# Stage order in the software-pipelined loops of the dilated attention and the bidirectional mLSTM

A Trainium2 kernel in Tile, reviewed for correctness before it was run.

## The reference

~~~python
import math
import jax
import jax.numpy as jnp
from jax import lax
import numpy as np
D_MODEL = 1024
BATCH = 1
SEQ = 1024
DEPTH = 2
MIX_W = 256
N_BRANCH = 4
GM_CHUNK = 128
GM_GROUPS = 4
GM_GD = MIX_W // GM_GROUPS
ATT_HEADS = 4
ATT_HD = MIX_W // ATT_HEADS
DIL_PATTERNS = ((128, 1), (512, 4), (2048, 16))
ATT_BLOCK = 64
REL_BUCKETS = 32
REL_MAX_DIST = 1024
ML_HEADS = 4
ML_HD = MIX_W // ML_HEADS
ML_CHUNK = 64
ML_CONV = 3
POOL_WINDOWS = (2, 4, 8, 16)
POOL_GD = MIX_W // len(POOL_WINDOWS)
N_EXPERTS = 16
EXPERT_FF = 1024
EC_FACTOR = 2
DEEPNORM_ALPHA = (2 * DEPTH) ** 0.25
DEEPNORM_BETA = (8 * DEPTH) ** -0.25
LN_EPS = 1e-5
IN_SIZES = (MIX_W, MIX_W,
            3 * MIX_W,
            4 * MIX_W,
            2 * ML_HEADS, 2 * ML_HEADS,
            MIX_W,
            N_BRANCH * D_MODEL)
N_IN = 10 * MIX_W + 4 * ML_HEADS + N_BRANCH * D_MODEL
kernel_name = 'hybrid_gated_mixers_ec_moe_encoder'
def _standardize(x):
    xf = x.astype(jnp.float32)
    mu = jnp.mean(xf, axis=-1, keepdims=True)
    var = jnp.mean(jnp.square(xf - mu), axis=-1, keepdims=True)
    return (xf - mu) * lax.rsqrt(var + LN_EPS)
def layer_norm(x, g, b):
    return (_standardize(x) * g + b).astype(x.dtype)
def gmlp_spatial_gate(u, v, ln_g, ws, bs):
    B, S, _ = u.shape
    vn = (_standardize(v) * ln_g).astype(v.dtype)
    vc = vn.reshape(B, S // GM_CHUNK, GM_CHUNK, GM_GROUPS, GM_GD)
    mixed = jnp.einsum('gpq,bcqgd->bcpgd', ws, vc) + jnp.transpose(bs)[None, None, :, :, None]
    return u * mixed.reshape(B, S, MIX_W)
def t5_bucket(rel):
    half = REL_BUCKETS // 2
    max_exact = half // 2
    ret = jnp.where(rel > 0, half, 0)
    n = jnp.abs(rel)
    nf = jnp.maximum(n, 1).astype(jnp.float32)
    large = max_exact + (jnp.log(nf / max_exact) / math.log(REL_MAX_DIST / max_exact)
                         * (half - max_exact)).astype(jnp.int32)
    large = jnp.minimum(large, half - 1)
    return ret + jnp.where(n < max_exact, n, large)
def dilated_window_attention(q, k, v, rel_bias, window, dil):
    B, S, H, Dh = q.shape
    side = (window // 2) // dil
    L = S // dil
    nb = -(-L // ATT_BLOCK)
    Lp = nb * ATT_BLOCK
    def to_blocks(t):
        t = t.reshape(B, L, dil, H, Dh).transpose(0, 2, 3, 1, 4)
        t = jnp.pad(t, ((0, 0), (0, 0), (0, 0), (0, Lp - L), (0, 0)))
        return t.reshape(B, dil, H, nb, ATT_BLOCK, Dh)
    def band(t):
        tp = jnp.pad(t, ((0, 0), (0, 0), (0, 0), (1, 1), (0, 0), (0, 0)))
        return jnp.concatenate([tp[:, :, :, :-2], tp[:, :, :, 1:-1], tp[:, :, :, 2:]], axis=4)
    qb = to_blocks(q)
    kw = band(to_blocks(k))
    vw = band(to_blocks(v))
    rel_local = jnp.arange(3 * ATT_BLOCK)[None, :] - ATT_BLOCK - jnp.arange(ATT_BLOCK)[:, None]
    bias = jnp.transpose(rel_bias[t5_bucket(dil * rel_local)], (2, 0, 1))
    kpos = (jnp.arange(nb)[:, None] - 1) * ATT_BLOCK + jnp.arange(3 * ATT_BLOCK)[None, :]
    valid = (jnp.abs(rel_local) <= side)[None] & ((kpos >= 0) & (kpos < L))[:, None, :]
    logits = (jnp.einsum('brhnqd,brhnkd->brhnqk', qb, kw).astype(jnp.float32) * ATT_HD ** -0.5
              + bias[:, None].astype(jnp.float32))
    logits = jnp.where(valid, logits, -1e30)
    lse = jax.nn.logsumexp(logits, axis=-1)
    p = jnp.exp(logits - lse[..., None])
    o = jnp.einsum('brhnqk,brhnkd->brhnqd', p.astype(v.dtype), vw)
    o = o.reshape(B, dil, H, Lp, Dh)[:, :, :, :L].transpose(0, 3, 1, 2, 4).reshape(B, S, H, Dh)
    lse = lse.reshape(B, dil, H, Lp)[..., :L].transpose(0, 3, 1, 2).reshape(B, S, H)
    return o, lse
def dilated_mixture_attention(q, k, v, rel_bias):
    outs, lses = [], []
    for window, dil in DIL_PATTERNS:
        o, l = dilated_window_attention(q, k, v, rel_bias, window, dil)
        outs.append(o)
        lses.append(l)
    wts = jax.nn.softmax(jnp.stack(lses, axis=0), axis=0)
    return jnp.einsum('pbsh,pbshd->bshd', wts.astype(q.dtype), jnp.stack(outs, axis=0))
def depthwise_conv(x, w):
    K, C = w.shape
    pad = K // 2
    return lax.conv_general_dilated(x, w[:, None, :], window_strides=(1,),
                                    padding=[(pad, K - 1 - pad)],
                                    dimension_numbers=('NWC', 'WIO', 'NWC'),
                                    feature_group_count=C)
def mlstm_scan(q, k, v, li, lf):
    B, H, S, Dh = q.shape
    nc = S // ML_CHUNK
    def chunks(t):
        return jnp.moveaxis(t.reshape(B, H, nc, ML_CHUNK, *t.shape[3:]), 2, 0)
    tri = jnp.tril(jnp.ones((ML_CHUNK, ML_CHUNK), dtype=bool))
    def step(carry, inp):
        C, n, m = carry
        qc, kc, vc, lic, lfc = inp
        b = jnp.cumsum(lfc, axis=-1)
        D = jnp.where(tri, b[..., :, None] - b[..., None, :] + lic[..., None, :], -jnp.inf)
        m_inter = b + m[..., None]
        m_t = jnp.maximum(jnp.max(D, axis=-1), m_inter)
        inter_w = jnp.exp(m_inter - m_t)
        s = jnp.einsum('bhtd,bhsd->bhts', qc, kc) * jnp.exp(D - m_t[..., None])
        num = (jnp.einsum('bhts,bhsd->bhtd', s, vc)
               + inter_w[..., None] * jnp.einsum('bhvk,bhtk->bhtv', C, qc))
        den = jnp.sum(s, axis=-1) + inter_w * jnp.einsum('bhk,bhtk->bht', n, qc)
        h = num / jnp.maximum(jnp.abs(den), jnp.exp(-m_t))[..., None]
        g = b[..., -1]
        w_s = g[..., None] - b + lic
        m_new = jnp.maximum(g + m, jnp.max(w_s, axis=-1))
        decay = jnp.exp(g + m - m_new)
        ws = jnp.exp(w_s - m_new[..., None])
        C = decay[..., None, None] * C + jnp.einsum('bhs,bhsv,bhsk->bhvk', ws, vc, kc)
        n = decay[..., None] * n + jnp.einsum('bhs,bhsk->bhk', ws, kc)
        return (C, n, m_new), h
    init = (jnp.zeros((B, H, Dh, Dh), jnp.float32), jnp.zeros((B, H, Dh), jnp.float32),
            jnp.zeros((B, H), jnp.float32))
    _, hs = lax.scan(step, init, (chunks(q), chunks(k), chunks(v), chunks(li), chunks(lf)))
    return jnp.moveaxis(hs, 0, 2).reshape(B, H, S, Dh)
def bidirectional_mlstm(q, k, v, li, lf):
    flip = lambda t: jnp.flip(t, axis=2)
    fwd = mlstm_scan(q, k, v, li[0], lf[0])
    bwd = flip(mlstm_scan(flip(q), flip(k), flip(v), flip(li[1]), flip(lf[1])))
    return fwd + bwd
def head_norm(h, g):
    B, H, S, Dh = h.shape
    mu = jnp.mean(h, axis=-1, keepdims=True)
    var = jnp.mean(jnp.square(h - mu), axis=-1, keepdims=True)
    hn = (h - mu) * lax.rsqrt(var + LN_EPS)
    return hn.transpose(0, 2, 1, 3).reshape(B, S, H * Dh) * g
def pool_mixer(xd, pool_w, pool_scale):
    B, S, _ = xd.shape
    xg = xd.reshape(B, S, len(POOL_WINDOWS), POOL_GD).astype(jnp.float32)
    cs = jnp.pad(jnp.cumsum(xg, axis=1), ((0, 0), (1, 0), (0, 0), (0, 0)))
    pos = jnp.arange(S)
    outs = []
    for gi, win in enumerate(POOL_WINDOWS):
        lo = jnp.clip(pos - win // 2, 0, S)
        hi = jnp.clip(pos + win // 2, 0, S)
        cg = cs[:, :, gi]
        mean = (cg[:, hi] - cg[:, lo]) / (hi - lo).astype(jnp.float32)[None, :, None]
        outs.append(mean - xg[:, :, gi])
    pooled = jnp.stack(outs, axis=2).astype(xd.dtype)
    mixed = jnp.einsum('bsgi,gio->bsgo', pooled, pool_w)
    return mixed.reshape(B, S, MIX_W) * pool_scale
def mixer_sublayer(x, w_in, b_in, gm_ln_g, gm_ws, gm_bs, rel_bias, ml_conv, ml_fbias,
                   ml_norm_g, pool_w, pool_scale, w_branch, w_out):
    B, S, _ = x.shape
    h = jnp.einsum('bsd,dn->bsn', x, w_in) + b_in
    split_points = np.cumsum(IN_SIZES)[:-1].tolist()
    a_u, a_v, b_qkv, c_qkvo, c_ig, c_fg, d_x, gate_raw = jnp.split(h, split_points, axis=-1)
    y_a = gmlp_spatial_gate(jax.nn.gelu(a_u), jax.nn.gelu(a_v), gm_ln_g, gm_ws, gm_bs)
    qkv = b_qkv.reshape(B, S, 3, ATT_HEADS, ATT_HD)
    y_b = dilated_mixture_attention(qkv[:, :, 0], qkv[:, :, 1], qkv[:, :, 2], rel_bias)
    y_b = y_b.reshape(B, S, MIX_W)
    c_qk = jax.nn.silu(depthwise_conv(c_qkvo[..., :2 * MIX_W], ml_conv))
    heads = lambda t: t.reshape(B, S, ML_HEADS, ML_HD).transpose(0, 2, 1, 3).astype(jnp.float32)
    c_q = heads(c_qk[..., :MIX_W])
    c_k = heads(c_qk[..., MIX_W:]) * ML_HD ** -0.5
    c_v = heads(c_qkvo[..., 2 * MIX_W:3 * MIX_W])
    c_o = c_qkvo[..., 3 * MIX_W:]
    li = c_ig.reshape(B, S, 2, ML_HEADS).astype(jnp.float32).transpose(2, 0, 3, 1)
    lf = jax.nn.log_sigmoid(c_fg.reshape(B, S, 2, ML_HEADS).astype(jnp.float32)
                            + ml_fbias).transpose(2, 0, 3, 1)
    y_c = head_norm(bidirectional_mlstm(c_q, c_k, c_v, li, lf), ml_norm_g)
    y_c = (jax.nn.sigmoid(c_o.astype(jnp.float32)) * y_c).astype(x.dtype)
    y_d = pool_mixer(d_x, pool_w, pool_scale)
    ys = jnp.stack([y_a, y_b.astype(x.dtype), y_c, y_d.astype(x.dtype)], axis=2)
    proj = jnp.einsum('bsnc,ncd->bsnd', ys, w_branch)
    gates = jax.nn.sigmoid(gate_raw.reshape(B, S, N_BRANCH, D_MODEL))
    merged = jnp.einsum('bsnd,bsnd->bsd', gates, proj)
    return jnp.einsum('bsd,de->bse', merged, w_out)
def expert_choice_ffn(x, w_router, w1, w3, w2):
    B, T, D = x.shape
    cap = EC_FACTOR * T // N_EXPERTS
    aff = jax.nn.softmax(jnp.einsum('btd,de->bte', x, w_router).astype(jnp.float32), axis=-1)
    gate, idx = lax.top_k(jnp.swapaxes(aff, 1, 2), cap)
    xs = jax.vmap(lambda xb, ib: xb[ib])(x, idx)
    hid = jax.nn.silu(jnp.einsum('becd,edf->becf', xs, w1)) * jnp.einsum('becd,edf->becf', xs, w3)
    ye = jnp.einsum('becf,efd->becd', hid, w2) * gate[..., None].astype(x.dtype)
    scatter = lambda yb, ib: jnp.zeros((T, D), yb.dtype).at[ib.reshape(-1)].add(yb.reshape(-1, D))
    return jax.vmap(scatter)(ye, idx)
def setup_inputs(seed: int = 0) -> dict:
    key = jax.random.key(seed)
    ks = jax.random.split(key, 24)
    nrm = lambda k, shape, scale: jax.random.normal(k, shape, jnp.float32) * scale
    L = DEPTH
    return {
        'x': nrm(ks[0], (BATCH, SEQ, D_MODEL), 1.0),
        'w_in': nrm(ks[1], (L, D_MODEL, N_IN), D_MODEL ** -0.5),
        'b_in': nrm(ks[2], (L, N_IN), 0.02),
        'gm_ln_g': 1.0 + nrm(ks[3], (L, MIX_W), 0.02),
        'gm_ws': nrm(ks[4], (L, GM_GROUPS, GM_CHUNK, GM_CHUNK), GM_CHUNK ** -0.5),
        'gm_bs': 1.0 + nrm(ks[5], (L, GM_GROUPS, GM_CHUNK), 0.02),
        'rel_bias': nrm(ks[6], (REL_BUCKETS, ATT_HEADS), 0.3),
        'ml_conv': nrm(ks[7], (L, ML_CONV, 2 * MIX_W), ML_CONV ** -0.5),
        'ml_fbias': jnp.linspace(3.0, 6.0, ML_HEADS, dtype=jnp.float32) + nrm(ks[8], (L, 2, ML_HEADS), 0.1),
        'ml_norm_g': 1.0 + nrm(ks[9], (L, MIX_W), 0.02),
        'pool_w': nrm(ks[10], (L, len(POOL_WINDOWS), POOL_GD, POOL_GD), POOL_GD ** -0.5),
        'pool_scale': 1.0 + nrm(ks[11], (L, MIX_W), 0.02),
        'w_branch': nrm(ks[12], (L, N_BRANCH, MIX_W, D_MODEL), MIX_W ** -0.5),
        'w_out': nrm(ks[13], (L, D_MODEL, D_MODEL), D_MODEL ** -0.5 * DEEPNORM_BETA),
        'ln1_g': 1.0 + nrm(ks[14], (L, D_MODEL), 0.02),
        'ln1_b': nrm(ks[15], (L, D_MODEL), 0.02),
        'w_router': nrm(ks[16], (L, D_MODEL, N_EXPERTS), D_MODEL ** -0.5),
        'w_e1': nrm(ks[17], (L, N_EXPERTS, D_MODEL, EXPERT_FF), D_MODEL ** -0.5),
        'w_e3': nrm(ks[18], (L, N_EXPERTS, D_MODEL, EXPERT_FF), D_MODEL ** -0.5),
        'w_e2': nrm(ks[19], (L, N_EXPERTS, EXPERT_FF, D_MODEL), EXPERT_FF ** -0.5 * DEEPNORM_BETA),
        'ln2_g': 1.0 + nrm(ks[20], (L, D_MODEL), 0.02),
        'ln2_b': nrm(ks[21], (L, D_MODEL), 0.02),
    }
def reference(x, w_in, b_in, gm_ln_g, gm_ws, gm_bs, rel_bias, ml_conv, ml_fbias, ml_norm_g,
              pool_w, pool_scale, w_branch, w_out, ln1_g, ln1_b, w_router, w_e1, w_e3, w_e2,
              ln2_g, ln2_b):
    for l in range(DEPTH):
        mix = mixer_sublayer(x, w_in[l], b_in[l], gm_ln_g[l], gm_ws[l], gm_bs[l], rel_bias,
                             ml_conv[l], ml_fbias[l], ml_norm_g[l], pool_w[l], pool_scale[l],
                             w_branch[l], w_out[l])
        x = layer_norm(DEEPNORM_ALPHA * x + mix, ln1_g[l], ln1_b[l])
        ffn = expert_choice_ffn(x, w_router[l], w_e1[l], w_e3[l], w_e2[l])
        x = layer_norm(DEEPNORM_ALPHA * x + ffn, ln2_g[l], ln2_b[l])
    return x
_first_inputs = setup_inputs
def setup_inputs(seed=0):
    import zlib
    import numpy as np
    out = dict(_first_inputs(seed))
    spreads = {}
    factors = {'gm_ln_g': 8.0, 'gm_bs': 8.0, 'rel_bias': 6.208, 'ml_norm_g': 8.0, 'pool_scale': 8.0}
    for name, (base, spread) in spreads.items():
        noise = np.random.default_rng([zlib.crc32(name.encode()), seed]).standard_normal(out[name].shape)
        drawn = base * np.exp(spread * noise) if base else spread * noise
        out[name] = jnp.asarray(drawn.astype(out[name].dtype))
    for name, factor in factors.items():
        out[name] = (out[name] * factor).astype(out[name].dtype)
    return out
_narrow_inputs = setup_inputs
def setup_inputs(seed=0):
    out = dict(_narrow_inputs(seed))
    wider = {'gm_ln_g': 4.68, 'gm_bs': 4.07, 'ml_norm_g': 5.0, 'pool_scale': 3.13}
    for name, times in wider.items():
        mean = out[name].mean()
        out[name] = (mean + times * (out[name] - mean)).astype(out[name].dtype)
    return out
_drawn_inputs = setup_inputs
def setup_inputs(seed=0):
    import zlib
    import numpy as np
    out = dict(_drawn_inputs(seed))
    spreads = {}
    factors = {}
    for name, (base, spread) in spreads.items():
        noise = np.random.default_rng([zlib.crc32(name.encode()), seed]).standard_normal(out[name].shape)
        drawn = base * np.exp(spread * noise) if base else spread * noise
        out[name] = jnp.asarray(drawn.astype(out[name].dtype))
    for name, factor in factors.items():
        out[name] = (out[name] * factor).astype(out[name].dtype)
    return out
~~~

## The kernel before

This version passed the check below.

Parts that the change does not touch are left out, as marked.

~~~python
import math
from contextlib import ExitStack
import numpy as np
import concourse.bass as bass
import concourse.tile as tile
from concourse import mybir
from concourse._compat import with_exitstack
F32 = mybir.dt.float32
F32R = mybir.dt.float32r
BF = mybir.dt.bfloat16
I32 = mybir.dt.int32
AF = mybir.ActivationFunctionType
OP = mybir.AluOpType
AX = mybir.AxisListType
DEPTH = 2
S = 1024
D = 1024
MW = 256
NE = 16
CAP = 128
N_IN = 6672
ALPHA = float((2 * DEPTH) ** 0.25)
EPS = 1e-5
NEG = -1e30
RTW = 896
# ... lines 26 to 36 left out
C_ID, C_MF, C_MB, C_J, C_P, C_INV, C_EDGE = 0, 128, 256, 384, 392, 393, 395
NCONST = C_EDGE + 32
WHOLE_K = 3
# ... lines 40 to 126 left out
def tile_encoder_trunk(ctx: ExitStack, tc: tile.TileContext, I, out, dbg=None, depth=DEPTH):
    nc = tc.nc
    sp = ctx.enter_context(tc.tile_pool(name="slots", bufs=45))
    io = ctx.enter_context(tc.tile_pool(name="io", bufs=1))
    hp_ = ctx.enter_context(tc.tile_pool(name="half", bufs=3))
    cp = ctx.enter_context(tc.tile_pool(name="const", bufs=1))
    sm = ctx.enter_context(tc.tile_pool(name="small", bufs=2))
    ps = ctx.enter_context(tc.tile_pool(name="psum", bufs=8, space=bass.MemoryType.PSUM))
    dp = ctx.enter_context(tc.tile_pool(name="dram", bufs=1, space=bass.MemoryType.DRAM))
    ctx.enter_context(tc.manual_schedule())
    def slot(shape, dtype=F32, name="s"):
        return sp.tile(shape, dtype, tag="S", name=name)
    def half(shape, dtype=F32, name="h"):
        return hp_.tile(shape, dtype, tag="H", name=name)
    def bank(name="pt"):
        return ps.tile([128, 512], F32, tag="P", name=name)
    def dram(shape, name):
        return dp.tile(shape, F32, name=name)
    W = Weights(nc, slot)
    cst = cp.tile([128, NCONST], F32, name="cst")
# ... lines 147 to 149 left out
    ones = cp.tile([128, 128], F32, name="ones")
    nc.gpsimd.memset(ones, 1.0)
    mhalf = cp.tile([128, 32], F32, name="mhalf")
    nc.gpsimd.memset(mhalf, -0.5)
    tri_b = cp.tile([128, 128], BF, name="tri_b")
    iota_b = cp.tile([128, 128], BF, name="iota_b")
    ones_b = cp.tile([128, 128], BF, name="ones_b")
    nc.gpsimd.memset(ones_b, 1.0)
    aux = cp.tile([128, 8, NE, 5], BF, name="aux")
    pw_bd = cp.tile([128, 2, 128], F32, name="pw_bd")
# ... lines 160 to 167 left out
    def toeplitz():
        t5 = slot([33, RTW], F32, "t5")
        nc.gpsimd.dma_start(t5, I["t5"])
        rb = cp.tile([33, 4], F32, name="rb")
# ... lines 172 to 185 left out
    RT = dram([4, 128, RTW], "RT")
    GD = [dram([4, 8, 128, S], f"GD{l}") for l in range(depth)]
    YT = [[dram([2, 128, S], f"YT{l}_{n}") for n in range(4)] for l in range(depth)]
    VD = [dram([S, MW], f"VD{l}") for l in range(depth)]
    QK = [[dram([128, 2, S], f"QK{l}_{i}") for i in range(2)] for l in range(depth)]
    CO = [dram([128, 8, MW], f"CO{l}") for l in range(depth)]
    RD = [dram([16, 2, 2, 128], f"RD{l}") for l in range(depth)]
    AN = [dram([S, 8], f"AN{l}") for l in range(depth)]
    BN = [dram([S, 8], f"BN{l}") for l in range(depth)]
    X1 = [dram([S, D], f"X1{l}") for l in range(depth)]
    XA = [dram([S, D], f"XA{l}") for l in range(depth)]
    XN = [dram([S, D], f"XN{l}") for l in range(depth)]
# ... lines 198 to 201 left out
    P_ORDER = ["av", "au", "bv", "cv", "co", "cq", "ck", "dx", "bq", "bk"]
    FORM_B = {"cq", "ck", "dx", "bq", "bk"}
    BR = [0, 3, 2, 1]
# ... lines 205 to 277 left out
    def layer_vectors(l, BB=None, early=False):
        b = I["b_in"]
        if BB is None:
            BB = slot([128, 784], F32, "BB")
# ... lines 282 to 284 left out
        BC = slot([128, 512], F32, "BC")
        RV = slot([76, 128], F32, "RV")
# ... lines 287 to 302 left out
        GB = cp.tile([128, 520], F32, name="GB")
# ... lines 304 to 309 left out
        wr = cp.tile([128, 8, NE], F32, name="wr")
        nc.sync.dma_start(wr, I["w_router"][l].rearrange("(k p) e -> p k e", p=128))
        return dict(BB=BB, BC=BC, GB=GB, RV=RV, wsr=wsr, wr=wr)
    def late_vectors(L):
# ... lines 314 to 316 left out
        CV = cp.tile([128, 76], F32, name="CV")
        nc.vector.tensor_copy(CV, p[:, 0:76])
        CVh = cp.tile([128, 32], F32, name="CVh")
# ... lines 320 to 346 left out
    def ln_stats(z, eps):
        st = sm.tile([128, 2, 6], F32, name="st")
# ... lines 349 to 351 left out
    def ln_mv(st, eps):
        mv = sm.tile([128, 4], F32, name="mv", bufs=4)
# ... lines 354 to 384 left out
    def gmlp(l, L, T):
        u, v = T.pop("u"), T.pop("v")
        st = sm.tile([128, 8, 6], F32, name="gst", bufs=1)
        mv = sm.tile([128, 8, 2], F32, name="gmv", bufs=1)
# ... lines 389 to 393 left out
        ve = sm.tile([128, 8, 2], F32, name="gve", bufs=1)
# ... lines 395 to 420 left out
    def poolmix(l, L, T):
        X2 = T.pop("dx")
        CV = L["CV"]
        yt = pair([128, S], "yd")
        for ct in range(2):
            X = X2[ct]
            A, B = slot([128, 1040], F32, "pa"), slot([128, 1040], F32, "pb")
# ... lines 428 to 430 left out
            nc.vector.tensor_tensor(B[r0:, 2:1039], A[r0:, 1:1038], A[r0:, 3:1040], op=OP.add)
            yield
            if ct == 1:
                nc.vector.tensor_tensor(A[:, 4:1037], B[:, 2:1035], B[:, 6:1039], op=OP.add)
                yield
                nc.vector.tensor_tensor(B[64:, 8:1033], A[64:, 4:1029], A[64:, 12:1037], op=OP.add)
                yield
            C = slot([128, S], F32, "pc")
            for hh, src in ((0, A), (1, B)):
                r = slice(64 * hh, 64 * hh + 64)
                s = src[r, 8:1032]
                nc.vector.scalar_tensor_tensor(C[r], s, cst[r, C_INV + ct:C_INV + ct + 1], X[r, 8:1032],
                                               op0=OP.mult, op1=OP.subtract)
                for e0, t0 in ((0, 0), (8, S - 8)):
                    es = slice(C_EDGE + 16 * ct + e0, C_EDGE + 16 * ct + e0 + 8)
                    nc.vector.tensor_tensor(C[r, t0:t0 + 8], s[:, t0:t0 + 8], cst[r, es], op=OP.mult)
                    nc.vector.tensor_tensor(C[r, t0:t0 + 8], C[r, t0:t0 + 8], X[r, 8 + t0:16 + t0], op=OP.subtract)
                yield
            for hf in range(2):
                p = bank("pp")
                nc.tensor.matmul(p, pw_bd[:, ct, :], C[:, 512 * hf:512 * hf + 512], start=True, stop=True)
                nc.scalar.activation(yt[ct][:, 512 * hf:512 * hf + 512], p, AF.Copy, scale=CV[:, 42 + ct:43 + ct])
                yield
        store_y(l, 3, yt)
    def attention(l, L, T):
        qT, kT = T.pop("bq"), T.pop("bk")
        vd = VD[l]
        def rows(r0, ap):
            return bass.AP(tensor=vd.tensor, offset=vd.offset + r0 * MW, ap=ap)
        VA = pair([128, 4, MW], "VA")
        nc.gpsimd.dma_start(VA[0][:, 1:4, :], rows(64, [[MW, 128], [128 * MW, 3], [1, MW]]))
        nc.gpsimd.dma_start(VA[0][64:128, 0, :], rows(0, [[MW, 64], [1, MW]]))
        nc.gpsimd.dma_start(VA[0][0:64, 0, :], rows(960, [[MW, 64], [1, MW]]))
        nc.gpsimd.dma_start(VA[1], rows(448, [[MW, 128], [128 * MW, 4], [1, MW]]))
        biasA = slot([128, 4, 256], F32, "biasA")
        for h in range(4):
            toep(biasA[:, h, :], h, 0, 256)
        OT = [pair([128, S], f"OT{i}") for i in range(2)]
        MS = sm.tile([128, 16, 4, 2], F32, name="MS", tag="u1", bufs=1)
        VB, biasB = [], []
        yield
        st = {}
        def late():
            VB.extend(pair([128, 4, MW], "VB"))
            for kt in range(2):
                nc.gpsimd.dma_start(VB[kt], rows(512 * kt, [[4 * MW, 128], [1, 4 * MW]]))
            biasB.extend(pair([128, 2, 384], "biasB"))
            for h in range(4):
                toep(biasB[h // 2][:, h % 2, :], h, 384, 384)
        def qk(u):
            SL = slot([128, 4, 256], F32, "SL")
            pb = [bank("sq"), bank("sq")]
            k0, k1 = (64 if u == 0 else 0), (192 if u == 7 else 256)
            for h in range(4):
                pr, po = h // 2, 64 * (h % 2)
                if u < 8:
                    ql = qT[pr][po:po + 64, 128 * u:128 * u + 128]
                    kr = kT[pr][po:po + 64, 128 * u - 64 + k0:128 * u - 64 + k1]
                else:
                    hf, r = divmod(u - 8, 4)
                    ql = qT[pr][po:po + 64, 512 * hf + r:512 * hf + 512:4]
                    kr = kT[pr][po:po + 64, r:S:4]
                nc.tensor.matmul(pb[h % 2][:, 256 * pr + k0:256 * pr + k1], ql, kr,
                                 start=True, stop=True)
            for h in range(4):
                if u < 8:
                    bi = biasA[:, h, k0:k1]
                else:
                    hf = (u - 8) // 4
                    bi = biasB[h // 2][:, h % 2, 128 * (1 - hf):128 * (1 - hf) + 256]
                nc.vector.tensor_tensor_reduce(
                    out=SL[:, h, k0:k1], in0=pb[h % 2][:, 256 * (h // 2) + k0:256 * (h // 2) + k1], in1=bi,
                    scale=1.0, scalar=-3.0e38, op0=OP.add, op1=OP.max, accum_out=MS[:, u, h, 0:1])
            st[u] = (SL, k0, k1)
        def ex(u):
            SL, k0, k1 = st[u]
            NM = sm.tile([128, 4], F32, name="NM")
            nc.vector.tensor_scalar(NM, MS[:, u, :, 0], -1.0, None, op0=OP.mult)
            if k0 > 0:
                nc.gpsimd.memset(SL[:, :, 0:k0], 0.0)
            if k1 < 256:
                nc.gpsimd.memset(SL[:, :, k1:256], 0.0)
            for h in range(4):
                nc.scalar.activation(SL[:, h, k0:k1], SL[:, h, k0:k1], AF.Exp, bias=NM[:, h:h + 1],
                                     accum_out=MS[:, u, h, 1:2])
        def tr(u):
            SL, k0, k1 = st[u]
            PT = slot([128, 4, 2, 128], F32, "PT")
            for hp in range(2):
                p = bank("ptr")
                for a in range(2):
                    for kt in range(2):
                        nc.tensor.transpose(p[:, 256 * a + 128 * kt:256 * a + 128 * kt + 128],
                                            SL[:, 2 * hp + a, 128 * kt:128 * kt + 128], ident)
                pv = p.rearrange("p (a k q) -> p a k q", a=2, k=2)
                if hp == 0:
                    nc.scalar.copy(PT[:, 0:2], pv)
                else:
                    nc.vector.tensor_copy(PT[:, 2:4], pv)
            st[u] = PT
        def pvm(u):
            PT = st.pop(u)
            p = bank("pv")
            for h in range(4):
                pr, po = h // 2, 64 * (h % 2)
                for kt in range(2):
                    if u < 8:
                        j = (u + kt) % 8
                        vl = VA[j // 4][:, j % 4, 64 * h:64 * h + 64]
                    else:
                        vl = VB[kt][:, (u - 8) % 4, 64 * h:64 * h + 64]
                    nc.tensor.matmul(p[po:po + 64, 128 * pr:128 * pr + 128], vl, PT[:, h, kt, :],
                                     start=(kt == 0), stop=(kt == 1))
            uu = u % 8
            for pr in range(2):
                nc.scalar.copy(OT[u // 8][pr][:, 128 * uu:128 * uu + 128], p[:, 128 * pr:128 * pr + 128])
        for i in range(16 + 3):
            if i < 16:
                qk(i)
            if 0 <= i - 1 < 16:
                ex(i - 1)
            yield
            if 0 <= i - 2 < 16:
                tr(i - 2)
            yield
            if 0 <= i - 3 < 16:
                pvm(i - 3)
            if i == 5:
                late()
            yield
            if i == 10:
                nc.gpsimd.dma_start(AN[l].rearrange("(a q) e -> q a e", q=128),
                                    MS[:, 0:8].rearrange("p a h e -> p a (h e)"))
        del qT, kT, VA, VB, biasA, biasB
        nc.gpsimd.dma_start(BN[l].rearrange("(f i r) e -> i f (r e)", f=2, r=4),
                            MS[:, 8:16].rearrange("p (f r) h e -> p f (r h e)", f=2))
        OS = sm.tile([128, 16, 4, 2], F32, name="OS", tag="u2", bufs=1)
        nc.gpsimd.dma_start(OS[:, 0:8].rearrange("p a h e -> p a (h e)"),
                            BN[l].rearrange("(a q) e -> q a e", q=128))
        nc.gpsimd.dma_start(OS[:, 8:16].rearrange("p (f r) h e -> p f (r h e)", f=2),
                            AN[l].rearrange("(f i r) e -> i f (r e)", f=2, r=4))
        for _ in range(4):
            yield
        E = half([128, 4, 16, 4], F32, "attE")
        nc.vector.tensor_tensor(E[:, 0], MS[:, :, :, 0], OS[:, :, :, 0], op=OP.max)
        nc.vector.tensor_tensor(E[:, 1], MS[:, :, :, 0], E[:, 0], op=OP.subtract)
        nc.vector.tensor_tensor(E[:, 2], OS[:, :, :, 0], E[:, 0], op=OP.subtract)
        nc.scalar.activation(E[:, 1:3], E[:, 1:3], AF.Exp)
        yield
        nc.vector.tensor_tensor(E[:, 0], E[:, 1], MS[:, :, :, 1], op=OP.mult)
        nc.vector.tensor_tensor(E[:, 3], E[:, 2], OS[:, :, :, 1], op=OP.mult)
        nc.vector.tensor_tensor(E[:, 0], E[:, 0], E[:, 3], op=OP.add)
        nc.vector.reciprocal(E[:, 0], E[:, 0])
        nc.vector.tensor_tensor(E[:, 1], E[:, 1], E[:, 0], op=OP.mult)
        yield
        for i in range(2):
            for hf in range(2):
                EX = slot([128, 4, 4, 64], F32, "EX")
                u0 = 8 * i + 4 * hf
                nc.scalar.copy(EX, E[:, 1, u0:u0 + 4, :][:, :, :, None].to_broadcast([128, 4, 4, 64]))
                yield
                for pr in range(2):
                    p = bank("pw")
                    for j in range(4):
                        nc.tensor.transpose(p[:, 128 * j:128 * j + 128],
                                            EX[:, j, 2 * pr:2 * pr + 2, :].rearrange("p h e -> p (h e)"), ident)
                    o = OT[i][pr][:, 512 * hf:512 * hf + 512]
                    nc.vector.tensor_tensor(o, o, p, op=OP.mult)
                yield
        yt = pair([128, S], "yb")
        for pr in range(2):
            for hf in range(2):
                hs = slice(512 * hf, 512 * hf + 512)
                nc.vector.tensor_tensor(
                    yt[pr][:, hs].rearrange("p (i r) -> p i r", r=4),
                    OT[0][pr][:, hs].rearrange("p (i r) -> p i r", r=4),
                    OT[1][pr][:, hs].rearrange("p (r i) -> p i r", r=4), op=OP.add)
        store_y(l, 1, yt)
    def mlstm(l, L, T):
        CV, GB = L["CV"], L["GB"]
        IGF, VV = T.pop("igf"), T.pop("cv")
        pre = [T.pop("cq"), T.pop("ck")]
        nc.vector.tensor_tensor(IGF[:, 1], IGF[:, 1],
                                GB[:, 512:520].rearrange("p (d h) -> p d h", d=2)[:, :, None, :]
                                .to_broadcast([128, 2, 8, 4]), op=OP.add)
        p = bank("pr")
        for g in range(2):
            nc.tensor.transpose(p[:64, 128 * g:128 * g + 128], IGF[:, g].rearrange("p d c h -> p (d c h)"), ident)
        R2 = half([64, 2, 128], F32, "mrow2")
        R = slot([64, 8, 128], F32, "mrows")
        LI, Z = R2[:, 0, :], R2[:, 1, :]
        LF, Bc, ML, T0, T1, T2, T3, T4 = [R[:, i, :] for i in range(8)]
        nc.vector.tensor_copy(R2, p[:64, 0:256].rearrange("p (g s) -> p g s", g=2))
        yield
        nc.scalar.activation(T0, Z, AF.Abs)
        nc.scalar.activation(T0, T0, AF.Exp, scale=-1.0)
        nc.vector.tensor_scalar(T1, T0, 1.0, None, op0=OP.add)
        nc.scalar.activation(T2, T1, AF.Ln)
        nc.vector.scalar_tensor_tensor(T3, T1, 1.0, T0, op0=OP.subtract, op1=OP.subtract)
        nc.vector.reciprocal(T4, T1)
        nc.vector.tensor_tensor(T3, T3, T4, op=OP.mult)
        nc.vector.scalar_tensor_tensor(LF, Z, 0.0, T2, op0=OP.min, op1=OP.subtract)
        nc.vector.tensor_tensor(LF, LF, T3, op=OP.add)
        yield
        f, b = slice(0, 32), slice(32, 64)
        nc.vector.tensor_tensor_scan(Bc[f], ones[f], LF[f], 0.0, op0=OP.mult, op1=OP.add)
        nc.vector.tensor_tensor_scan(Bc[b][:, ::-1], ones[b], LF[b][:, ::-1], 0.0, op0=OP.mult, op1=OP.add)
        nc.vector.tensor_tensor_scan(ML[f], LF[f], LI[f], NEG, op0=OP.add, op1=OP.max)
        nc.vector.tensor_tensor_scan(ML[b][:, ::-1], LF[b][:, ::-1], LI[b][:, ::-1], NEG, op0=OP.add, op1=OP.max)
        gm = sm.tile([64, 2], F32, name="gm", bufs=1)
        for j, src in ((0, Bc), (1, ML)):
            nc.vector.tensor_copy(gm[f, j:j + 1], src[f, 127:128])
            nc.vector.tensor_copy(gm[b, j:j + 1], src[b, 0:1])
        yield
        p = bank("pr")
        for j in range(2):
            nc.tensor.transpose(p[0:1, 64 * j:64 * j + 64], gm[:, j:j + 1], ident[:64, :64])
        cr = sm.tile([1, 5, 64], F32, name="cr", tag="u0", bufs=1)
        def dch(ap, d):
            v = ap.rearrange("o (d c h) -> o d h c", d=2, c=8)[:, d]
            return v if d == 0 else v[:, :, ::-1]
        def dhc(ap, d):
            return ap.rearrange("o (d h c) -> o d h c", d=2, c=8)[:, d]
        for d in range(2):
            for j in range(2):
                nc.vector.tensor_copy(dhc(cr[:, j], d), dch(p[0:1, 64 * j:64 * j + 64], d))
        G0, ME, GZ, MN, MP = [cr[:, i] for i in range(5)]
        def first(ap):
            return ap.rearrange("o (r c) -> o r c", c=8)[:, :, 0]
        nc.vector.tensor_copy(GZ, G0)
        nc.vector.memset(first(GZ), NEG)
        nc.vector.tensor_tensor(first(ME), first(ME), first(G0), op=OP.max)
        nc.vector.tensor_tensor_scan(MN, GZ, ME, 0.0, op0=OP.add, op1=OP.max)
        nc.vector.memset(first(MP), 0.0)
        nc.vector.tensor_copy(MP.rearrange("o (r c) -> o r c", c=8)[:, :, 1:8],
                              MN.rearrange("o (r c) -> o r c", c=8)[:, :, 0:7])
        rr = sm.tile([1, 3, 64], F32, name="rr", bufs=1)
        nc.vector.tensor_tensor(GZ, G0, MN, op=OP.subtract)
        nc.vector.tensor_tensor(ME, GZ, MP, op=OP.add)
        for d in range(2):
            nc.vector.tensor_copy(dch(rr[:, 0], d), dhc(MP, d))
            nc.vector.tensor_copy(dch(rr[:, 1], d), dhc(GZ, d))
            nc.vector.tensor_copy(dch(rr[:, 2], d), dhc(ME, d))
        yield
# ... lines 675 to 678 left out
        mg = sm.tile([64, 2], F32, name="mg", bufs=1)
        nc.vector.tensor_copy(mg, p[:64, 0:2])
        decP = sm.tile([128, 2, 8, 2], F32, name="decP", bufs=1)
# ... lines 682 to 686 left out
        MT, RR, AA, IW, EM, WS = T0, T1, T2, T3, T4, Z
# ... lines 688 to 700 left out
        CL = sm.tile([128, 4, 2, 8, 4], F32, name="CL", bufs=1)
# ... lines 702 to 713 left out
                nc.vector.scalar_tensor_tensor(y, x[:, 0:S], w[0], y, op0=OP.mult, op1=OP.add)
                yield
                nc.vector.scalar_tensor_tensor(y, x[:, 2:S + 2], w[2], y, op0=OP.mult, op1=OP.add)
                nc.scalar.activation(t, y, AF.Tanh, scale=0.5)
                yield
                nc.vector.scalar_tensor_tensor(y, t, 1.0, y, op0=OP.add, op1=OP.mult)
                ys.append(y)
            qk.append(ys)
        del pre, x, t, ys, y
        qT, kT = qk
        yield
        kt = pair([128, 4, MW], "kt")
        for hf in range(2):
            for ct in range(2):
                p = bank("pk")
                for k in range(4):
                    c = 4 * hf + k
                    nc.tensor.transpose(p[:, 128 * k:128 * k + 128], kT[ct][:, 128 * c:128 * c + 128], ident)
                nc.scalar.copy(kt[hf][:, :, 128 * ct:128 * ct + 128], p.rearrange("p (k s) -> p k s", k=4))
            yield
        CS = pair([128, 8, 2, 65], "CS")
        for pr in range(2):
            nc.vector.memset(CS[pr][:, 0, 0], 0.0)
            nc.vector.memset(CS[pr][:, 7, 1], 0.0)
        wv = {}
        def mk_wv(i):
            w = half([128, 2, 4, 65], F32, "wv")
            for d in range(2):
                c = i if d == 0 else 7 - i
                nc.vector.tensor_tensor(w[:, d], VV[c // 4][:, c % 4],
                                        cWS[:, d, c, :][:, :, None].to_broadcast([128, 4, 65]), op=OP.mult)
            wv[i] = w
        mk_wv(0)
        yield
        for i in range(7):
            if i + 1 < 7:
                mk_wv(i + 1)
            w = wv.pop(i)
            for d in range(2):
                c, nx = (i, i + 1) if d == 0 else (7 - i, 6 - i)
                p = bank("pu")
                for pr in range(2):
                    nc.tensor.matmul(p[:, 130 * pr:130 * pr + 130], kt[c // 4][:, c % 4, 128 * pr:128 * pr + 128],
                                     w[:, d, 2 * pr:2 * pr + 2, :], start=True, stop=True)
                for pr in range(2):
                    for hh in range(2):
                        r = slice(64 * hh, 64 * hh + 64)
                        nc.vector.scalar_tensor_tensor(
                            CS[pr][r, nx, d, :], CS[pr][r, c, d, :], decP[r, d, c, pr:pr + 1],
                            p[r, 130 * pr + 65 * hh:130 * pr + 65 * hh + 65], op0=OP.mult, op1=OP.add)
            yield
        del w, kt
        HS = pair([128, 4, MW], "HS")
        st = {}
        def rload(c):
            Rb = slot([128, 2, 2, 2, 128], F32, "Rb")
            for d in range(2):
                nc.gpsimd.dma_start(Rb[:, d].rearrange("p e a s -> p (e a s)"),
                                    bass.AP(tensor=RD[l].tensor, offset=RD[l].offset + (d * 8 + c) * 512,
                                            ap=[[0, 128], [1, 512]]))
            st["r", c] = Rb
        def ea(c):
            Rb = st["r", c]
            for d in range(2):
                for h in range(4):
                    rv = Rb[:, d, h % 2, h // 2]
                    nc.vector.scalar_tensor_tensor(rv, rv, cA[:, d, c, h:h + 1], maskd[d], op0=OP.add, op1=OP.min)
            nc.scalar.activation(Rb, Rb, AF.Exp)
        def sc(c):
            p = [bank("ps"), bank("ps")]
            cs = slice(128 * c, 128 * c + 128)
            for h in range(4):
                pr, po = h // 2, 64 * (h % 2)
                nc.tensor.matmul(p[h % 2][:, 128 * pr:128 * pr + 128], kT[pr][po:po + 64, cs], qT[pr][po:po + 64, cs],
                                 start=True, stop=True)
            st["s", c] = p
        def wm(c):
            p, Rb = st.pop(("s", c)), st["r", c]
            for e in range(2):
                rv = Rb[:, :, e].rearrange("p d a s -> p d (a s)")
                nc.vector.scalar_tensor_tensor(rv, p[e][:, None, 0:256].to_broadcast([128, 2, 256]), 1.0 / 32, rv,
                                               op0=OP.mult, op1=OP.mult)
        def inter(c):
            pi = [bank("pi"), bank("pi")]
            for h in range(4):
                pr, po = h // 2, 64 * (h % 2)
                nc.tensor.matmul(pi[h % 2][:, 130 * pr:130 * pr + 130],
                                 qT[pr][po:po + 64, 128 * c:128 * c + 128],
                                 CS[pr][po:po + 64, c].rearrange("p d e -> p (d e)"), start=True, stop=True)
            N = half([128, 2, 4, 65], F32, "N")
            for e in range(2):
                nc.scalar.copy(N[:, :, e:4:2, :], pi[e][:, 0:260].rearrange("p (a d e) -> p d a e", a=2, d=2))
            nc.vector.tensor_tensor(N, N, cIW[:, :, c, :][:, :, :, None].to_broadcast([128, 2, 4, 65]), op=OP.mult)
            st["n", c] = N
        def pvm(c):
            Rb, N = st.pop(("r", c)), st["n", c]
            for d in range(2):
                p = bank("po")
                for h in range(4):
                    nc.tensor.matmul(p[:, 65 * h:65 * h + 65], Rb[:, d, h % 2, h // 2], VV[c // 4][:, c % 4, h, :],
                                     start=True, stop=True)
                nc.vector.tensor_tensor(N[:, d], N[:, d], p[:, 0:260].rearrange("p (h e) -> p h e", h=4), op=OP.add)
        def hn(c):
            N = st.pop(("n", c))
            dn = sm.tile([128, 2, 4], F32, name="dn")
            den = N[:, :, :, 64]
            nc.vector.scalar_tensor_tensor(dn, den, -1.0, den, op0=OP.mult, op1=OP.max)
            nc.vector.tensor_tensor(dn, dn, cEM[:, :, c, :], op=OP.max)
            nc.vector.reciprocal(dn, dn)
            nc.vector.tensor_tensor(N[:, :, :, 0:64], N[:, :, :, 0:64],
                                    dn[:, :, :, None].to_broadcast([128, 2, 4, 64]), op=OP.mult)
            nc.vector.tensor_tensor(HS[c // 4][:, c % 4].rearrange("p (h e) -> p h e", h=4), N[:, 0, :, 0:64],
                                    N[:, 1, :, 0:64], op=OP.add)
        rload(0)
        rload(1)
        yield
        for i in range(8 + 3):
            if i < 8:
                ea(i)
                sc(i)
                if i + 2 < 8:
                    rload(i + 2)
            yield
            if 0 <= i - 1 < 8:
                wm(i - 1)
                inter(i - 1)
            yield
            if 0 <= i - 2 < 8:
                pvm(i - 2)
            if 0 <= i - 3 < 8:
                hn(i - 3)
            yield
        del qT, kT, qk, CS, VV
        co = pair([128, 4, MW], "co")
        for hf in range(2):
            nc.gpsimd.dma_start(co[hf], CO[l][:, 4 * hf:4 * hf + 4, :])
        yield
        yt = pair([128, S], "yc")
        for hf in range(2):
            H = HS[hf]
            hs = H.rearrange("p c (h e) -> p (c h) e", e=64)
            mu = sm.tile([128, 16], F32, name="mu")
            va = sm.tile([128, 2, 16], F32, name="va")
            SQ = slot([128, 16, 64], F32, "SQ")
            nc.vector.tensor_reduce(mu, hs, axis=AX.X, op=OP.add)
            nc.vector.tensor_scalar(mu, mu, 1.0 / 64, None, op0=OP.mult)
            nc.vector.tensor_tensor(hs, hs, mu[:, :, None].to_broadcast([128, 16, 64]), op=OP.subtract)
            nc.scalar.activation(SQ, hs, AF.Square)
            yield
            nc.vector.tensor_reduce(va[:, 0], SQ, axis=AX.X, op=OP.add)
            nc.vector.tensor_scalar(va[:, 0], va[:, 0], 1.0 / 64, EPS, op0=OP.mult, op1=OP.add)
            nc.gpsimd.tensor_tensor(va[:, 1], va[:, 0], mhalf[:, 0:16], op=OP.pow)
            nc.vector.scalar_tensor_tensor(H, co[hf], 1.0, H, op0=OP.add, op1=OP.mult)
            yield
            nc.vector.tensor_tensor(hs, hs, va[:, 1][:, :, None].to_broadcast([128, 16, 64]), op=OP.mult)
            nc.vector.tensor_tensor(H, H, GB[:, None, 256:512].to_broadcast([128, 4, 256]), op=OP.mult)
            yield
            yield
            yield from transposes_to(yt, H, hf)
        store_y(l, 2, yt)
    def mixers_main(l, L, T, XT, rows):
        BB, BC = L.pop("BB"), L.pop("BC")
        def tile_a(t, nm, ncol, wk, evac):
            p = bank("pa")
            for k in range(8):
                if t == 0:
                    for k0, k1, i in names[l, nm]:
                        if k == k0:
                            wh, wl = W.get(i)
                            for kk in range(k0, k1):
                                wk[kk] = (wh[:, kk - k0], wl[:, kk - k0])
                mm3(p[:, :ncol], xt_cols(XT[0], k, 128 * t, 128), xt_cols(XT[1], k, 128 * t, 128), wk[k][0], wk[k][1], k == 0, k == 7)
            evac(t, p)
            if t == 7:
                for _, _, i in names[l, nm]:
                    W.done(i)
        def form_a(nm, ncol, evac):
            wk = {}
            for t in range(8):
                tile_a(t, nm, ncol, wk, evac)
                yield
        def form_b(i, evac):
            wh, wl = W.get(i)
            for hf in range(2):
                p = bank("pb")
                for k in range(8):
                    mm3(p, wh[:, k], wl[:, k], xt_cols(XT[0], k, 512 * hf, 512), xt_cols(XT[1], k, 512 * hf, 512),
                        k == 0, k == 7)
                    if k == 3:
                        yield
                evac(hf, p)
                if hf == 1:
                    W.done(i)
                yield
        def ev_gelu(dst, b0):
            def f(t, p):
                o = dst[t // 4][:, t % 4, :]
                nc.vector.tensor_tensor(o, p[:, 0:256], BB[:, b0:b0 + 256], op=OP.add)
                nc.scalar.activation(o, o, AF.Gelu_apprx_tanh)
            return f
        T["v"] = pair([128, 4, MW], "gv")
        T["u"] = pair([128, 4, MW], "gu")
        ev_v, ev_u = ev_gelu(T["v"], 256), ev_gelu(T["u"], 0)
        wv, wu = {}, {}
        apply, stats = rows
        stats(0)
        xr = {0: apply(0)}
        stats(1)
        if l:
            W.step()
            W.step()
        to_xt(xr.pop(0), 0, XT)
        xr[1] = apply(1)
        stats(2)
        for t in range(8):
            if t + 2 < 8 and t:
                xr[t + 2] = apply(t + 2)
            if 0 < t < 7:
                to_xt(xr.pop(t + 1), t + 1, XT)
            if t == 0:
                xr[t + 2] = apply(t + 2)
            tile_a(t, "av", 256, wv, ev_v)
            if t + 3 < 8:
                stats(t + 3)
            tile_a(t, "au", 256, wu, ev_u)
            if t == 0:
                to_xt(xr.pop(1), 1, XT)
            yield
        del xr, wv, wu, apply, stats, rows
        late_vectors(L)
        CV, CVh = L["CV"], L["CVh"]
        T["ready_a"] = True
        if l == 0:
            consts_late()
            toeplitz()
        bvt = {}
        IGF = sm.tile([128, 2, 2, 8, 4], F32, name="IGF", bufs=1)
        def ev_bv(t, p):
            q = t // 4
            if t % 4 == 0:
                bvt[0] = slot([128, 4, MW], F32, "bvt")
            nc.vector.tensor_tensor(bvt[0][:, t % 4, :], p[:, 0:256], BB[:, 512:768], op=OP.add)
            nc.vector.tensor_tensor(IGF[:, :, :, t, :], p[:, 256:272].rearrange("p (g d h) -> p g d h", g=2, d=2),
# ... lines 957 to 961 left out
        VV = pair([128, 4, 4, 65], "VV")
# ... lines 963 to 1063 left out
    def out_main(l, L, MG, xsrc, R, nxt):
        CV, gw = L["CV"], L.pop("wr")
        bw = half([128, 8, NE], F32, name="bw")
        gs = sm.tile([128, 2, NE], F32, name="gs", bufs=1)
        gc = sm.tile([128, 2, NE], F32, name="gc", bufs=1)
# ... lines 1069 to 1074 left out
        LG = pair([128, D], "lg")
# ... lines 1076 to 1115 left out
        BUDGET = {2: 26, 3: 28, 5: 31, 6: 35}
        for t in range(8):
# ... lines 1118 to 1122 left out
            st = sm.tile([128, 2, 6], F32, name="st")
# ... lines 1124 to 1155 left out
    def affinities(L, t, p, mv, R):
        AF_, gc = R[0], L["gc"]
        rs = sm.tile([128, 4 + NE], F32, name="rs")
# ... lines 1159 to 1167 left out
    def topk_stage(R, t0, t):
# ... lines 1169 to 1195 left out
        TB = [tb[:, i, :] for i in range(8)]
# ... lines 1197 to 1249 left out
    def topk(l, R):
# ... lines 1251 to 1253 left out
        th = sm.tile([128, NE], F32, name="th", bufs=1)
        GE = sm.tile([128, 2, 8, NE], BF, name="GE", tag="u2", bufs=1)
        Q = half([128, 4, 8, NE], F32, "Q")
# ... lines 1257 to 1273 left out
        need = sm.tile([128, NE], F32, name="need", bufs=1)
# ... lines 1275 to 1277 left out
        pos = sm.tile([128, 8, NE], F32, name="pos", tag="u1", bufs=1)
# ... lines 1279 to 1285 left out
    def moe(l, pos, tail):
        st = {}
        def pick(e):
# ... lines 1289 to 1298 left out
            ax = sm.tile([128, 8], F32, name="ax", bufs=4)
            idx = sm.tile([128, 1], I32, name="idx", bufs=4)
# ... lines 1301 to 1312 left out
            xw = sm.tile([128, 128], F32, name="xw", tag="u2", bufs=1)
# ... lines 1314 to 1381 left out
        def y(e):
# ... lines 1383 to 1385 left out
            ye = io.tile([128, D], F32, name="ye")
# ... lines 1387 to 1419 left out
        for t in range(8):
# ... lines 1421 to 1425 left out
            if t == 0:
                LG = pair([128, D], "lg2")
# ... lines 1428 to 1438 left out
        for k, _ in enumerate(prod("w2", NE - 1, hT, py)):
# ... lines 1440 to 1443 left out
            if k == 2:
                nc.vector.tensor_scalar(ax[:, 5:6], ax[:, 0:1], 128.0, ax[:, 1:2], op0=OP.mult, op1=OP.add)
                nc.vector.tensor_scalar(ax[:, 5:6], ax[:, 5:6], 1.0, None, op0=OP.add)
                d8 = sm.tile([128, 8], F32, name="d8")
# ... lines 1448 to 1473 left out
    def finish(l, tail):
        zs, LG = tail[0], tail[4]
        mvs, ps_ = {}, tail[5]
        def stats(t):
            z = zs[t]
            st = sm.tile([128, 2, 6], F32, name="st")
# ... lines 1480 to 1496 left out
    def finish_last(l, tail):
        zs, yeh, yel, ohT, LG, pf = tail
        pend = {}
        for t in range(8 + 1):
            if t < 8:
# ... lines 1502 to 1504 left out
                st = sm.tile([128, 2, 6], F32, name="st")
# ... lines 1506 to 1528 left out
    LV = {}
    for l in range(depth):
        T = {}
# ... lines 1532 to 1534 left out
        L = LV.pop(l)
# ... lines 1536 to 1540 left out
        XT = alloc_xt()
# ... lines 1542 to 1544 left out
        MG = [[slot([128, 2, 512], F32, f"mg{i}{hf}") for hf in range(2)] for i in range(4)]
# ... lines 1546 to 1548 left out
        AF_ = sm.tile([128, 8, NE], F32, name="aff", tag="u0", bufs=1)
        R = (AF_, half([NE, 128], F32, "TK"), [0])
# ... lines 1551 to 1570 left out
_INS = ['x', 'w_in', 'b_in', 'gm_ln_g', 'gm_ws', 'gm_bs', 'rel_bias', 'ml_conv', 'ml_fbias', 'ml_norm_g',
        'pool_w', 'pool_scale', 'w_branch', 'w_out', 'ln1_g', 'ln1_b', 'w_router', 'w_e1', 'w_e3', 'w_e2',
        'ln2_g', 'ln2_b']
def kernel(**inputs):
# ... lines 1575 to 1583 left out
    for name, a in src.items():
        arrays[f"in_{name}_dram"] = a
        args[name] = nc.dram_tensor(f"in_{name}_dram", a.shape, mybir.dt.from_np(a.dtype), kind="ExternalInput").ap()
    out = nc.dram_tensor("out_0_dram", (S, D), F32, kind="ExternalOutput").ap()
# ... lines 1588 to 1592 left out
~~~

## The change

Both mixer loops are software pipelines whose stages are spread over three yields per trip. The change issues work whose inputs are already available at the head of each trip. In attention, the value product `pvm(i - 3)` now precedes the scores of block `i`; in the mLSTM, the inter-chunk product `inter(i - 1)` now precedes the decay weights and scores of chunk `i`. The tensor engine then has ready matmuls while the vector and scalar engines work on the newest block, and the number of yields stays the same.

~~~diff
--- before.py
+++ after.py
@@ -544,18 +544,18 @@
             uu = u % 8
             for pr in range(2):
                 nc.scalar.copy(OT[u // 8][pr][:, 128 * uu:128 * uu + 128], p[:, 128 * pr:128 * pr + 128])
         for i in range(16 + 3):
+            if 0 <= i - 3 < 16:
+                pvm(i - 3)
             if i < 16:
                 qk(i)
             if 0 <= i - 1 < 16:
                 ex(i - 1)
             yield
             if 0 <= i - 2 < 16:
                 tr(i - 2)
             yield
-            if 0 <= i - 3 < 16:
-                pvm(i - 3)
             if i == 5:
                 late()
             yield
             if i == 10:
@@ -827,17 +827,18 @@
         rload(0)
         rload(1)
         yield
         for i in range(8 + 3):
+            if 0 <= i - 1 < 8:
+                inter(i - 1)
             if i < 8:
                 ea(i)
                 sc(i)
                 if i + 2 < 8:
                     rload(i + 2)
             yield
             if 0 <= i - 1 < 8:
                 wm(i - 1)
-                inter(i - 1)
             yield
             if 0 <= i - 2 < 8:
                 pvm(i - 2)
             if 0 <= i - 3 < 8:
~~~

## The check

The check is the build for the chip, then a run in the instruction-level simulator with its race detector on. The run must end, and the outputs must be finite and agree with the reference within bounds. The ways it can end:

A. it passes
B. a data race: two accesses to the same memory (SBUF, PSUM or DRAM) that nothing orders, a PSUM bank conflict among them
C. a semaphore race: a wait that different increments can meet, or an increment or clear that is not ordered with a wait and can change what the wait sees
D. deadlock or hang: instructions wait on each other for ever, whether the build finds the cycle, the simulator stops, or the run times out
E. NaN or inf turns up in an output or on the way
F. wrong values: finite, but they differ from the reference by more than the check allows
G. a read of memory that was never written or still holds another tile's data, or an access out of bounds
H. the build refuses the kernel: no space, an operand or instruction that the hardware rules do not allow, or a check of the builder such as low-precision accumulation
I. the chip stops the program with an error

## The review, before the run

Trace order matters here because `tc.manual_schedule()` is in force. Every moved read must follow its producer in the trace, and each pool must fit its live tiles.

**Attention, data.** `pvm(u)` pops the `PT` that `tr(u)` stores with `st[u] = PT`. `tr(u)` runs in trip u+2 and `pvm(u)` now opens trip u+3, so the producer is still earlier. `pvm(8)` falls in trip 11 and needs `VB`; `late()` ran in trip 5. `qk(8)` in trip 8 finds `biasB` filled. `pvm(15)` opens trip 18, before `del qT, kT, VA, VB, biasA, biasB` and before `OT` is scaled. The `AN` store at `i == 10` reads `MS[:, 0:8]`, last written by `ex(7)` in trip 8; neither moved.

**Attention, slots (tag S, 45).** The old order held SL(i), SL(i-1), SL(i-2), PT(i-3) and PT(i-2) at `tr(i - 2)`, five in all. The new order has dropped PT(i-3) by then and holds four. At the end of a trip both orders hold SL(i), SL(i-1) and PT(i-2), so `late()` meets the same pressure. No point is worse.

**mLSTM, data.** `inter(c)` reads `qT`, `CS` and `cIW`, all complete before the loop, and writes `N`. `wm(c)` touches only the score banks and `Rb`, so swapping them changes no value. `pvm(c)` needs both; it runs in trip c+2, after `inter(c)` and `wm(c)` in trip c+1. `inter(7)` is in trip 8 and `hn(7)` in trip 10. `rload`, `ea` and the lifetime of `Rb` are untouched.

**mLSTM, tag H (3 buffers).** This place deserves the least trust. `N` lives from `inter(c)` to `hn(c)`. At the head of trip i, `hn(i - 4)` has already run in the third segment of trip i-1, so N(i-3) and N(i-2) are live and N(i-1) makes three. N3 in trip 4 takes the slot that `hn(0)` released in trip 3. The old peak was also three, after the second segment.

The difference is that the third buffer is now held across the first yield. Another tenant among the branches is attention's `E = half(...)`, which stays live for about nine steps. If it were live there, the old code would also have needed a fourth buffer one segment later, unless `E` was released in exactly that gap. Attention starts after the mLSTM (`bq`, `bk` come last in `P_ORDER`) and writes `E` only after its whole 19-trip loop. The yield counts are unchanged, so the alignment is too. From the second segment of trip 8 onward the live sets are identical. `mrow2` and `wv` must already be gone, as the old peak of three shows.

**PSUM (8 banks).** `sc(i)` holds two banks until `wm(i)`. In the new first segment, sc(i-1) plus `pi` is four, `pi` is dropped on return, and sc(i) brings it back to four. The old first segment also peaked at four. Attention's banks are local to each function and cross no yield. Tile orders bank reuse, so the collisions between two engines that the Trainium skill's PSUM page describes are excluded.

**Accumulation.** Each `pvm` group in attention closes (`stop=(kt == 1)`) before the next opens in that bank, and the others are single matmuls. Clearing the written-bits with `start` therefore cannot harm an open sum.

**Deadlock.** Every wait created by the moved code refers to an instruction earlier in the trace, so the engine queues gain no cycle. No DMA or hand-made semaphore moved.

**Uninitialised reads.** The edge blocks u=0 and u=7 are still zeroed in `ex` before `tr` reads them. The `CS` boundary chunks are still memset before the recurrence.

**Numerics.** The arithmetic and operands are the same, so results should not change.

The residual risk is the omitted branch driver and any use of H or PSUM inside it.

A 94%, B 1%, C 0.5%, D 2%, E 0.5%, F 0.5%, G 0.5%, H 1%, I 0%

Forecast: A

## The result

The version passed the check. It also gave the right result on a Trainium2 chip.

## An earlier try

An earlier version of this change deadlocked:

~~~text
DeadlockException: Deadlock detected!
Tile N_3101 (needed by I-3102, InstTensorCopy from kernel.py::805) is waiting for a slot of tag 'H' of pool 'half' (bufs=3); all of that tag's slots are held by N_2862, N_2937, N_3014.
Tile po_3141 (needed by I-3142, InstMatmult from kernel.py::813) is waiting for a slot of tag 'P' of pool 'psum' (bufs=8); all of that tag's slots are held by pb_3107, pi_3095, pi_3096, po_3135, ps_2999, ps_3000, ps_3086, ps_3087.
If the tiles on a line above must be live at the same time, raise bufs= for their tag or give some of them another tag.
  line 1588, in kernel: with _tile.TileContext(nc) as tc:
~~~

From that version to this one:

~~~diff
--- before.py
+++ after.py
@@ -822,24 +822,25 @@
             nc.vector.reciprocal(dn, dn)
             nc.vector.tensor_tensor(N[:, :, :, 0:64], N[:, :, :, 0:64],
                                     dn[:, :, :, None].to_broadcast([128, 2, 4, 64]), op=OP.mult)
             nc.vector.tensor_tensor(HS[c // 4][:, c % 4].rearrange("p (h e) -> p h e", h=4), N[:, 0, :, 0:64],
                                     N[:, 1, :, 0:64], op=OP.add)
         rload(0)
         rload(1)
         yield
         for i in range(8 + 3):
+            if 0 <= i - 1 < 8:
+                inter(i - 1)
             if i < 8:
                 ea(i)
                 sc(i)
                 if i + 2 < 8:
                     rload(i + 2)
-                inter(i)
             yield
             if 0 <= i - 1 < 8:
                 wm(i - 1)
             yield
             if 0 <= i - 2 < 8:
                 pvm(i - 2)
             if 0 <= i - 3 < 8:
                 hn(i - 3)
             yield
~~~

## Which parts matter

Each of these was run through the same check:

- the change without its part at lines 548 to 548 (from `if i < 16:`) of the kernel before: read memory that it had not written, or went out of bounds ("RuntimeError: Attempt to read data for sbuf tensor OT00_3964 (id: 291) accessed memory that's potentially conflicting with /   - wraw_5321 (line 138, id: 407)")

## Why

**The tightest count is the three buffers of tag H.** `inter(c)` allocates `N` with `half(...)`, and `hn(c)` reads it last. In this version `inter(i - 1)` opens trip i, and `hn(i - 4)` ran in the third segment of trip i-1. The live tiles are then N(i-3), N(i-2) and N(i-1), which is exactly three. `inter(3)` opens trip 4 and takes the slot that `hn(0)` left in trip 3.

**The earlier try is the slip that breaks this.** It called `inter(i)` at the end of the first segment of trip i. N(0), N(1) and N(2) fit. In trip 3, N(3) is asked for while `hn(0)` stands in the third segment of that same trip. The three holders are all `N` tiles, and trip 3 is the first trip to ask for a fourth and cannot get past it. So N_3101 is N(3), and N_2862, N_2937 and N_3014 are N(0) to N(2).

In code order the waiter comes first: the copy of `inter(3)`, then the multiply by `cIW` on the vector engine, then `wm(2)`, `pvm(1)` and `hn(0)`. The copy waits for a slot that `hn(0)` must free. `hn(0)` is vector work behind the multiply, and the multiply waits for the copy. That closes the ring, taking the vector queue to run in code order under `tc.manual_schedule()`.

**The PSUM line in the message follows from it.** po_3135 and po_3141 are six numbers apart: one tile, four matmuls and one add. They are therefore the `d` = 0 and `d` = 1 banks of one `pvm` call, which comes after N_3101 in code and so is `pvm(1)`. All eight banks were taken:

- four by the scores of `sc(2)` and `sc(3)`, which `wm(2)` and `wm(3)` must drain;
- two by `pi`, waiting for the stuck copies;
- one by po_3135, whose add is on the vector engine;
- one by pb_3107, the bank name that `form_b` uses.

The repair also lowers the bank count. The earlier try held sc(i-1), sc(i) and `pi`, six banks, in the first segment. In code order this version finishes with `pi` before `sc(i)` asks, so the mLSTM needs four at once.

**mLSTM values.** `inter(c)` reads `qT`, `CS` and `cIW`, all complete before the loop. `wm(c)` touches only scores and `Rb`. `pvm(c)` comes one trip after both.

**Attention.** `tr(u)` stores `st[u] = PT` in trip u+2, and `pvm(u)` pops it at the head of trip u+3. `late()` fills `VB` in trip 5, and the first use is `pvm(8)` in trip 11. Freeing `PT` earlier lowers the demand on tag S.

The run without the added call at the head of the attention loop never executes attention's `pvm`, because the old call is gone too. Nothing then writes `OT` before the scaling reads it. The tool reports "Attempt to read data for sbuf tensor OT00_3964 (id: 291)" in memory potentially conflicting with wraw_5321. This shows that the call is needed, but not that the head of the trip is the only place for it.

**Not settled.** Whether the banks alone would have stopped the earlier try with a fourth H buffer was not run. Neither was the new order in one loop only, with the old order kept in the other. No timing is given, so the speed effect is unknown.

## On a chip

The result states that this version also gave the right result on a Trainium2 chip, so the values are confirmed there. The Trainium skill's page "PSUM — Partial Sum Buffer" says that two engines accessing one bank and 32-partition quadrant at the same time raise an error and mostly corrupt data, and that near the edge of the overlap data can be wrong without the error. How often the chip run was repeated, and whether the new order is faster, rests on nothing shown.

## The review in hindsight

The forecast was right. The deciding step was the count "N(i-3) and N(i-2) are live and N(i-1) makes three", tied to `hn(i - 4)` in the previous trip. The review called tag H the place that deserves the least trust, and the earlier try hung exactly there, one trip's shift of `inter` away.

The attention part was also closed by trip numbers: `tr(u)` in trip u+2, `pvm(u)` at the head of trip u+3, `late()` in trip 5 before `VB` is needed in trip 11.

One gap is real but small. The PSUM paragraph counts four banks for the mLSTM and treats attention, but gives no number for `mixers_main`, which runs beside them. Its `form_b` keeps a bank across `if k == 3: yield`, and pb_3107 is among the eight holders in the earlier try's message. The conclusion survives because the old order also peaked at four mLSTM banks, so the change does not raise that peak.

The statement that attention starts after the mLSTM is an inference from `P_ORDER`. The review did not rest on it alone: it also argued that the old order would have needed the same fourth buffer one segment later.

## What to carry to other kernels

When a stage of a software pipeline moves within a trip, count the live tiles of each tag at the new allocation point, with the trip number of every release. Where each trip requests and releases one tile, a request placed before the release in its trip needs one more buffer than the same request moved to the head of the next trip. When a deadlock message names two tags, place both waiters in code order: the later one may only be stuck behind the earlier one. A moved call has two halves, and leaving out the insertion drops the call; here that left `OT` unwritten.
